# A change to a kernel

A Trainium2 kernel in raw Bass. Each change is traced through the code before it is run; then its result is given, and at the end why.

## The inputs

From the reference program:

~~~python
D_MODEL = 1024
BATCH = 1
SEQ = 4096
DEPTH = 1
DEC_BATCH = 1
DEC_SEQ = 64
PAST_LEN = 4096
CHUNK = 64
RET_HEADS = 4
RET_DK = D_MODEL // 8
RET_DV = D_MODEL // 8
RET_WIDTH = RET_HEADS * RET_DV
ATT_HEAD_DIM = 64
ATT_Q_HEADS = (D_MODEL // 2) // ATT_HEAD_DIM
ATT_KV_HEADS = 2
ATT_GROUP = ATT_Q_HEADS // ATT_KV_HEADS
ATT_WIDTH = ATT_Q_HEADS * ATT_HEAD_DIM
WINDOW = 128
MIX_WIDTH = RET_WIDTH + ATT_WIDTH
IN_WIDTH = (2 * RET_HEADS * RET_DK + RET_HEADS * RET_DV + RET_WIDTH
            + ATT_WIDTH + 2 * ATT_KV_HEADS * ATT_HEAD_DIM + ATT_WIDTH)
ROPE_BASE = 10000.0
NORM_EPS = 1e-6
GN_EPS = 1e-5
kernel_name = "hymba_retention_swa_sink_stream_step"
_drawn_inputs = setup_inputs
def setup_inputs(seed: int = 0) -> dict:
    key = jax.random.key(seed)
    ks = jax.random.split(key, 16)
    f = jnp.float32
    D = D_MODEL
    x_prompt = jax.random.normal(ks[0], (BATCH, SEQ, D), f)
    x_sample = jax.random.normal(ks[1], (DEC_BATCH, DEC_SEQ, D), f)
    c_prompt = jax.random.normal(ks[2], (BATCH, D), f)
    c_sample = jax.random.normal(ks[3], (DEC_BATCH, D), f)
    state_ret = 0.5 * jax.random.normal(ks[4], (DEPTH, DEC_BATCH, RET_HEADS, RET_DK, RET_DV), f)
    cache_k = jax.random.normal(ks[5], (DEPTH, DEC_BATCH, WINDOW, ATT_KV_HEADS, ATT_HEAD_DIM), f)
    cache_v = jax.random.normal(ks[6], (DEPTH, DEC_BATCH, WINDOW, ATT_KV_HEADS, ATT_HEAD_DIM), f)
    norm_g = 1.0 + 0.02 * jax.random.normal(ks[7], (DEPTH, D), f)
    w_ada = 0.5 * jax.random.normal(ks[8], (DEPTH, D, 3 * D), f) * D ** -0.5
    b_ada = 0.01 * jax.random.normal(ks[9], (DEPTH, 3 * D), f)
    w_in = jax.random.normal(ks[10], (DEPTH, D, IN_WIDTH), f) * D ** -0.5
    sink = 0.5 * jax.random.normal(ks[11], (DEPTH, ATT_Q_HEADS), f)
    w_out = jax.random.normal(ks[12], (DEPTH, MIX_WIDTH, D), f) * MIX_WIDTH ** -0.5
    final_g = 1.0 + 0.02 * jax.random.normal(ks[13], (D,), f)
    return {"x_prompt": x_prompt, "x_sample": x_sample, "c_prompt": c_prompt, "c_sample": c_sample,
            "state_ret": state_ret, "cache_k": cache_k, "cache_v": cache_v,
            "norm_g": norm_g, "w_ada": w_ada, "b_ada": b_ada, "w_in": w_in, "sink": sink,
            "w_out": w_out, "final_g": final_g}
def setup_inputs(seed=0):
    import zlib
    import numpy as np
    out = dict(_drawn_inputs(seed))
    spreads = {}
    factors = {'sink': 38.765, 'final_g': 7.524}
    for name, (base, spread) in spreads.items():
        noise = np.random.default_rng([zlib.crc32(name.encode()), seed]).standard_normal(out[name].shape)
        drawn = base * np.exp(spread * noise) if base else spread * noise
        out[name] = __import__('jax').numpy.asarray(drawn.astype(out[name].dtype))
    for name, factor in factors.items():
        out[name] = (out[name] * factor).astype(out[name].dtype)
    return out
~~~

## The kernel

This version passes the check below. Parts that the changes do not touch are left out, as marked.

~~~python
from contextlib import ExitStack
import concourse.bass as bass
from concourse import mybir
F32 = mybir.dt.float32
F32R = mybir.dt.float32r
ALU = mybir.AluOpType
ACT = mybir.ActivationFunctionType
P = 128
D = 1024
KC = D // P
SEQ = 4096
NT = SEQ // P
SAMPLE = NT
HALF = P // 2
COLS = 512
RH = 4
DK = 128
HD = 64
QH = 8
IN_W = 3328
OFF_RQ, OFF_RK, OFF_RV, OFF_RG, OFF_AQ, OFF_KV, OFF_AG = 0, 512, 1024, 1536, 2048, 2560, 2816
KV = 256
# ... lines 23 to 25 left out
SCORE_SCALE = HD ** -0.5
MASKED = -1e30
def build_program(nc, x_prompt, x_sample, c_prompt, c_sample, state_ret, cache_k, cache_v, norm_g, w_ada,
# ... lines 29 to 32 left out
    with ctx:
        def sb(name, shape, dt=F32, where=ctx):
            return where.enter_context(nc.sbuf_tensor(name, shape, dt))
        def sem(name):
            return ctx.enter_context(nc.semaphore(name))
# ... lines 38 to 43 left out
        ident = sb("ident", [P, P])
# ... lines 45 to 53 left out
        zero = small[:, 25:26]
# ... lines 55 to 57 left out
        stage01 = sb("stage01", [P, 2, 2048], F32, phase_a)
# ... lines 59 to 86 left out
        h_scale = tiny_a[:, 108:124].rearrange("p (k c) -> p k c", c=2)
        h_shift = tiny_a[:, 124:140].rearrange("p (k c) -> p k c", c=2)
        mod_rows = s_t
        bias_rows = sb("bias_rows", [P, COLS], F32, phase_a)
# ... lines 91 to 111 stand in the diff
        mask = sb("mask", [P, 2, 2 * P])
        kv_cache = sb("kv_cache", [P, 3 * P])
        tiny_b = sb("tiny_b", [P, 64])
        neg_sink = tiny_b[:, 0:8]
        s_max = tiny_b[:, 8:16]
        s_bias = tiny_b[:, 16:24]
# ... lines 118 to 121 left out
        rden = tiny_b[:, 56:64]
# ... lines 123 to 125 left out
        bank = [ctx.enter_context(nc.psum_tensor(f"bank{i}", [P, COLS], F32)) for i in range(8)]
        za0, za1, xb0, xb1, qs_b, ky_b, out_b, upd_b = bank
        zb0, zb1, zb2, s0_b, s1_b, t0_b, t1_b, pv_b = bank
        c_loaded, mod_loaded, tab_loaded, state_loaded = (sem(n) for n in ("c_loaded", "mod_loaded", "tab_loaded", "state_loaded"))
        stage_loaded = [sem(f"stage{n}_loaded") for n in range(4)]
# ... lines 131 to 133 left out
        w_hi_done, w_lo_done, gate_rows, gate_stored, b_rows_loaded = (
            sem(n) for n in ("w_hi_done", "w_lo_done", "gate_rows", "gate_stored", "b_rows_loaded"))
        x_loaded, rope_loaded, h_stored, yr_stored = (sem(n) for n in ("x_loaded", "rope_loaded", "h_stored", "yr_stored"))
        ssq_done, rstd_mean, rstd_done, xn_done, x_transposed, h_done, hi_done, lo_done = (
            sem(n) for n in ("ssq_done", "rstd_mean", "rstd_done", "xn_done", "x_transposed", "h_done", "hi_done", "lo_done"))
        za_ready = sem("za_ready")
        zq_read, q_done, q_transposed, qt_done, zk_read, k_done, k_transposed, kt_done = (
            sem(n) for n in ("zq_read", "q_done", "q_transposed", "qt_done", "zk_read", "k_done", "k_transposed", "kt_done"))
        q_mul, k_mul = sem("q_mul"), sem("k_mul")
        vdec_done, v_done, rg_tanh, rg_done, s_ready, st_done, out_ready, upd_ready, state_done = (
            sem(n) for n in ("vdec_done", "v_done", "rg_tanh", "rg_done", "s_ready", "st_done", "out_ready",
                             "upd_ready", "state_done"))
        gn_stat_done, gn_mv_done, gn_var_done, gn_rstd_done, gn_done, yr_done, yr_transposed, yrt_done = (
            sem(n) for n in ("gn_stat_done", "gn_mv_done", "gn_var_done", "gn_rstd_done", "gn_done", "yr_done",
                             "yr_transposed", "yrt_done"))
        state_out = sem("state_out")
        fixed_loaded, hb_loaded, yr_loaded, cache_loaded, newer_loaded, kv_out = (
            sem(n) for n in ("fixed_loaded", "hb_loaded", "yr_loaded", "cache_loaded", "newer_loaded", "kv_out"))
# ... lines 152 to 165 stand in the diff
        fsq0_done, fsq_done, fsum_done, fmean_done, frstd_done, fin_done = (
            sem(n) for n in ("fsq0_done", "fsq_done", "fsum_done", "fmean_done", "frstd_done", "fin_done"))
        block = ctx.enter_context(nc.Block())
        def wait(eng, s, value):
            if not (isinstance(value, int) and value <= 0):
                eng.wait_ge(s, value)
        def heads(ap, n=RH):
# ... lines 173 to 178 stand in the diff
                   for g, off in enumerate((OFF_RQ, OFF_RK, OFF_RV, OFF_RG)) for s in range(2)]
        pieces += [("gate", w_ada_k[:, 2 * s:2 * s + 2, 2 * D:3 * D]) for s in range(4)]
        N_EARLY = len(pieces)
# ... lines 182 to 194 stand in the diff
        ada_no = {n: i for i, n in enumerate(n for n, p in enumerate(pieces) if p[0] in ("ada", "gate"))}
        def stage_view(n):
            ap = stages[slot_of[n]]
            if pieces[n][0] == "ada":
                return ap
            width = {"w": COLS, "gate": D, "kv": KV}[pieces[n][0]]
            return ap.rearrange("p (k n) -> p k n", n=width)
        def wait_piece_used(eng, n):
            if n in split_no:
                eng.wait_ge(w_lo_done, split_no[n] + 1)
            else:
                eng.wait_ge(ada_used, ada_no[n] + 1)
        def load_piece(eng, n):
# ... lines 208 to 214 stand in the diff
            if pieces[n][0] == "kv":
                return (wkvl if low else wkvh)[:, :, :]
            g, k = pieces[n][2:]
            return (wl if low else wh)[:, g, k:k + 4, :]
        def free_of_phase_a(eng, n):
            if n > N_EARLY:
                eng.wait_ge(za_ready, 4 * SAMPLE + pieces[n][2] + 1)
        def split_hi(act, n):
            arrived(act, n)
            free_of_phase_a(act, n)
            nc.scalar.activation(part_of(n, False), stage_view(n), ACT.Copy).then_inc(w_hi_done, 1)
        def split_lo(dve, n):
            dve.wait_ge(w_hi_done, split_no[n] + 1)
            nc.vector.tensor_tensor(part_of(n, True), stage_view(n), part_of(n, False).bitcast(F32),
                                    ALU.subtract).then_inc(w_lo_done, 1)
        FIRST_W, FIRST_GATE = KC, KC + 8
        def phase_tiles(eng, slot, last):
            slot(0, 0)
            slot(0, 1)
            with eng.Fori(1, NT // 2 - 1) as i:
                slot(i, 0)
                slot(i, 1)
            for t in range(NT - 2, last + 1):
                slot(t // 2, t % 2)
        def key_rows(rows, e):
            return rows[:, 0:2 * P].rearrange("p (g e d) -> p g e d", g=2, e=2)[:, :, e, :]
        def cached(rows, half, newer):
            at = slice(HALF * half, HALF * (half + 1))
# ... lines 243 to 248 stand in the diff
        def _(sp):
            for c, src in enumerate((c_prompt, c_sample)):
                sp.dma_start(c_in[:, c, :], src.rearrange("b (p k) -> (b p) k", k=KC)).then_inc(c_loaded, 16)
            sp.dma_start(ident[:, :], ident_tab).then_inc(c_loaded, 16)
# ... lines 253 to 255 left out
            with nc.allow_non_contiguous_dma(reason="a few short columns"):
                sp.dma_start(g_col, norm_g.rearrange("a (k p) -> (a p) k", p=P)).then_inc(mod_loaded, 16)
                sp.dma_start(b_col, b_ada[:, 0:2 * D].rearrange("a (k p) -> (a p) k", p=P)).then_inc(mod_loaded, 16)
# ... lines 259 to 262 left out
            sp.dma_start(qdec[:, :], qdec_tab.partition_broadcast(P)).then_inc(tab_loaded, 16)
# ... lines 264 to 273 left out
            def slot(i, u):
# ... lines 275 to 304 left out
                if static(i) and t == SAMPLE:
                    sp.wait_ge(state_done, NT)
                    sp.dma_start(ret_prompt.rearrange("h k v -> k h v"), heads(state[:, :])).then_inc(state_out, 16)
            phase_tiles(sp, slot, SAMPLE + 1)
            sp.wait_ge(state_done, NT + 1)
            sp.dma_start(ret_sample.rearrange("h k v -> k h v"), heads(state_s[:, :])).then_inc(state_out, 16)
# ... lines 311 to 314 left out
                load_piece(sp, n)
            sp.wait_ge(yr_stored, 16 * (SAMPLE + 1))
            sp.wait_ge(gate_stored, 32)
# ... lines 318 to 333 stand in the diff
                if not static(i) or t >= 2:
                    wait(sp, fin_done, t - 1)
                    if static(i) and t - 2 == SAMPLE:
# ... lines 337 to 342 stand in the diff
                        wait(sp, pv_ready, 2 * (t - 1))
                        wait(sp, v_shifted, t - 1)
                        for dst, src in cached(kv_rows[u], 0, 1):
                            sp.dma_start(dst, src).then_inc(newer_loaded, 16)
# ... lines 347 to 355 left out
                if static(i) and t in (NT - 1, SAMPLE):
                    sp.wait_ge(kv_done, t + 1)
# ... lines 358 to 368 left out
        def _(pool):
# ... lines 370 to 381 left out
            def slot(i, u):
# ... lines 383 to 385 left out
                if not static(i) or t >= 1:
                    wait(pool, gn_mv_done, t)
                    wait(pool, gn_done, t - 1)
                    nc.gpsimd.tensor_tensor(gn_var, gn_mv[:, :, 1], gn_eps, ALU.add).then_inc(gn_var_done, 1)
                    wait(pool, gn_var_done, t)
                    nc.gpsimd.tensor_tensor(gn_rstd, gn_var, neg_half[:, 0:4], ALU.pow).then_inc(gn_rstd_done, 1)
                if static(i) and t == NT - 2:
                    pool.wait_ge(xn_done, NT)
                    nc.gpsimd.memset(xt0[0:HALF, :], 0.0).then_inc(b_set, 1)
            pool.wait_ge(const_set, 2)
            prep(0, 0)
            phase_tiles(pool, slot, SAMPLE + 1)
# ... lines 398 to 404 stand in the diff
                front = not static(i) or t <= SAMPLE
# ... lines 406 to 414 stand in the diff
                        pool.wait_ge(cache_loaded, 6 * 16)
                        nc.gpsimd.tensor_copy(v_prev[:, :], kv_cache[:, 2 * P:3 * P]).then_inc(v_shifted, 1)
                    else:
                        nc.gpsimd.tensor_tensor(v_prev[:, :], kv_rows[1 - u][:, 2 * P:3 * P], zero.to_broadcast([P, P]),
                                                ALU.add).then_inc(v_shifted, 1)
                if static(i) and t == SAMPLE:
                    pool.wait_ge(y_stored[0], 16 * (NT // 2))
                    nc.gpsimd.memset(xt0[0:HALF, :], 0.0).then_inc(b_set, 1)
                if back:
                    xr = xts[1 - u]
                    wait(pool, xb_loaded[1 - u], 16 * (i + u))
                    wait(pool, o0_read, t)
                    nc.gpsimd.tensor_tensor(xr[:, 0:COLS], xr[:, 0:COLS], o_part[:, :], ALU.add).then_inc(x0_added, 1)
                    wait(pool, o1_read, t)
                    nc.gpsimd.tensor_tensor(xr[:, COLS:D], xr[:, COLS:D], o_part1[:, :], ALU.add).then_inc(x1_added, 1)
                    wait(pool, fsq_done, t)
                    wait(pool, fin_done, t - 1)
                    nc.gpsimd.tensor_tensor(meansq, ssq[:, 0:1], ssq[:, 1:2], ALU.add).then_inc(fsum_done, 1)
# ... lines 433 to 438 left out
        def _(act):
# ... lines 440 to 447 left out
            def modulate(i, u, sample=False):
# ... lines 449 to 456 left out
                for k in range(KC):
                    src = (xb0 if k < 4 else xb1)[:, (k % 4) * P + lo:(k % 4 + 1) * P]
                    last = nc.scalar.activation(hf[:, k, lo:P], src, ACT.Identity, bias=h_shift[:, k, c:c + 1],
                                                scale=h_scale[:, k, c:c + 1])
                last.then_inc(h_done, 1)
            def slot(i, u):
                t = 2 * i + u
                front = not static(i) or t <= SAMPLE
                back = not static(i) or t >= 1
# ... lines 466 to 496 left out
            def softmax(i, u, half):
                t = 2 * i + u
                n = 2 * t + half + 1
                wait(act, bias_done, n)
                for j in range(4):
                    h = 4 * half + j
                    nc.scalar.activation(s_row[:, j, :], s_row[:, j, :], ACT.Exp, bias=s_bias[:, h:h + 1],
                                         scale=SCORE_SCALE, accum_out=row_sum[:, h:h + 1])
                wait(act, sarg_done, n)
                nc.scalar.activation(sink_exp[:, 4 * half:4 * half + 4], sink_arg[:, 4 * half:4 * half + 4],
                                     ACT.Exp).then_inc(exp_done, 1)
            def p_out(i, u, half):
# ... lines 509 to 515 stand in the diff
                back = not static(i) or 1 <= t <= SAMPLE + 1
                prev = (i + (u - 1) // 2, (u + 1) % 2)
                if front:
                    wait(act, zb_ready, 3 * t + 1)
                    wait(act, pv_ready, 2 * (t - 1))
                    wait(act, v_shifted, t - 1)
                    lo = HALF if static(i) and t == SAMPLE else 0
                    keys = zb0[lo:P, 0:P].rearrange("p (g d) -> p g d", g=2).unsqueeze(2).to_broadcast([P - lo, 2, 2, HD])
                    nc.scalar.activation(kv_rows[u][lo:P, 0:2 * P].rearrange("p (g e d) -> p g e d", g=2, e=2), keys, ACT.Copy)
                    nc.scalar.activation(kv_rows[u][lo:P, 2 * P:3 * P], zb0[lo:P, P:2 * P], ACT.Copy).then_inc(kv_done, 1)
                if back:
                    softmax(*prev, 0)
# ... lines 528 to 534 stand in the diff
                if back:
                    p_out(*prev, 0)
# ... lines 537 to 559 stand in the diff
                    wait(act, ag_done, t + 1 if front else t)
                    wait(act, fsum_done, t - 1)
                    nc.scalar.activation(zb2[:, :], xr[:, 0:COLS], ACT.Square, scale=D ** -0.5, accum_out=ssq[:, 0:1]).then_inc(fsq0_done, 1)
                    wait(act, x1_added, t)
                    wait(act, fsq0_done, t)
                    nc.scalar.activation(zb2[:, :], xr[:, COLS:D], ACT.Square, scale=D ** -0.5, accum_out=ssq[:, 1:2]).then_inc(fsq_done, 1)
            phase_tiles(act, slot_b, SAMPLE + 1)
        @block.vector
        def _(dve):
# ... lines 569 to 572 left out
            V.scalar_tensor_tensor(c_silu, tT, 1.0, cT, ALU.add, ALU.mult).then_inc(c_ready, 1)
            dve.wait_ge(c_ready, 1)
            V.tensor_scalar(c_silu, c_silu, 0.5, None, ALU.mult).then_inc(c_ready, 1)
# ... lines 576 to 597 left out
            def slot(i, u):
                t = 2 * i + u
                front = not static(i) or t <= SAMPLE
                back = not static(i) or t >= 1
# ... lines 602 to 614 left out
                if back:
# ... lines 616 to 624 left out
                    for h in range(RH):
                        cols = slice(h * DK, (h + 1) * DK)
                        last = V.scalar_tensor_tensor(st[:, cols], st[:, cols], GAMMA[h] ** P, upd_b[:, cols], ALU.mult, ALU.add)
# ... lines 628 to 633 left out
                    for h in range(RH):
                        cols = slice(h * DK, (h + 1) * DK)
# ... lines 636 to 669 left out
                if static(i) and t == 1:
                    dve.wait_ge(ada_used, KC + 4)
                    dve.wait_ge(b_rows_loaded, 32)
                    for j in range(2):
                        rows = slice(32 * j, 32 * j + 2)
                        last = V.tensor_tensor(bias_rows[rows, :], upd_b[rows, :], bias_rows[rows, :], ALU.add)
# ... lines 676 to 685 left out
            for j in range(4):
                dst = (h_shift if j < 2 else h_scale)[:, 4 * (j % 2):4 * (j % 2) + 4, :]
                bias = b_col[:, 4 * j:4 * j + 4].unsqueeze(2).to_broadcast([P, 4, 2])
                last = V.tensor_tensor(dst, turned[:, :, 32 * j:32 * j + 2], bias, ALU.add)
            last.then_inc(mod_rows_out, 1)
            dve.wait_ge(mod_rows_out, 2)
            V.scalar_tensor_tensor(h_scale, h_scale, 1.0, g_col.unsqueeze(2).to_broadcast([P, KC, 2]), ALU.add,
                                   ALU.mult).then_inc(mod_ready, 1)
# ... lines 694 to 697 left out
            def split_hb(i, u):
# ... lines 699 to 702 left out
                wait(dve, bh_hi, t + 1)
                V.tensor_tensor(hl0[:, :, :], hf[:, :, :], hh0[:, :, :].bitcast(F32), ALU.subtract).then_inc(b_split, 1)
            split_lo(dve, N_EARLY)
            split_hb(0, 0)
# ... lines 707 to 713 stand in the diff
                t = 2 * i + u
                n = 2 * t + half + 1
                wait(dve, p_transposed, n - 1)
                wait(dve, sb_ready, n)
                wait(dve, sarg_done, n - 1)
                m = mask[:, 1 if static(i) and t == 0 else 0, :]
# ... lines 720 to 726 stand in the diff
                hs = slice(4 * half, 4 * half + 4)
                wait(dve, s_masked, n)
                wait(dve, exp_done, n - 2)
                V.scalar_tensor_tensor(s_bias[:, hs], s_max[:, hs], -SCORE_SCALE, neg_sink[:, hs], ALU.mult,
                                       ALU.min).then_inc(bias_done, 1)
                wait(dve, bias_done, n)
                V.tensor_tensor(sink_arg[:, hs], s_bias[:, hs], neg_sink[:, hs], ALU.subtract).then_inc(sarg_done, 1)
            def p_out(i, u, half):
# ... lines 735 to 741 stand in the diff
                V.scalar_tensor_tensor(xts[u][:, :], xts[u][:, :], rstd, fin_g[:, :], ALU.mult, ALU.mult).then_inc(fin_done, 1)
            def slot_b(i, u):
                t = 2 * i + u
                front = not static(i) or t <= SAMPLE
                back = not static(i) or 1 <= t <= SAMPLE + 1
                prev = (i + (u - 1) // 2, (u + 1) % 2)
                nxt = (i + (u + 1) // 2, (u + 1) % 2)
                if back:
                    mask_max(*prev, 0)
                if not static(i) or t >= 2:
                    final(i - 1, u)
                if static(i) and t == 0:
                    for n in range(N_EARLY + 5, len(pieces)):
                        split_lo(dve, n)
                if back:
# ... lines 757 to 786 stand in the diff
                    V.tensor_copy(yh[:, 0:4, :], yr_in[:, :, :]).then_inc(yr_hi, 1)
                    wait(dve, yr_hi, t + 1)
# ... lines 789 to 804 stand in the diff
            mm = nc.tensor.matmul
            def dense(out, xh, xl, weights, part=(0, 1, 2), chunks=range(KC), first=True, last=True):
                w_hi, w_lo = weights
                passes = [(xh, w_hi), (xh, w_lo), (xl, w_hi)]
                for n in part:
                    a, b = passes[n]
                    for k in chunks:
                        ins = mm(out, a[:, k, :], b[:, k, :], start=first and n == part[0] and k == chunks[0],
                                 stop=last and n == part[-1] and k == chunks[-1])
                return ins
            def group(g):
                return wh[:, g], wl[:, g]
# ... lines 817 to 837 left out
            def slot(i, u):
                t = 2 * i + u
                front = not static(i) or t <= SAMPLE
                back = not static(i) or t >= 1
# ... lines 842 to 905 left out
                if static(i) and t == 1:
                    pe.wait_ge(state_done, 1)
                    for s in range(4):
                        n = FIRST_GATE + s
                        arrived(pe, n)
                        for kk in range(2):
                            for j in range(2):
                                last = mm(upd_b[32 * j:32 * j + 2, :], c_silu[:, 2 * s + kk, :],
                                          stage_view(n)[:, kk, j * COLS:(j + 1) * COLS], start=s == 0 and kk == 0,
                                          stop=s == 3 and kk == 1, tile_position=(0, 32 * j))
                        last.then_inc(ada_used, 1)
                    pe.wait_ge(gate_rows, 1)
            phase_tiles(pe, slot, SAMPLE + 1)
            def scores(i, u, half):
# ... lines 920 to 933 stand in the diff
                wait(pe, exp_done, 2 * t + half + 1)
# ... lines 935 to 943 stand in the diff
                t = 2 * i + u
                wait(pe, pt0_done, 2 * t + half + 1)
# ... lines 946 to 958 stand in the diff
                front = not static(i) or t <= SAMPLE
                back = not static(i) or t >= 1
                prev = (i + (u - 1) // 2, (u + 1) % 2)
                if front:
                    wait(pe, b_split, t + 1)
                    wait(pe, o0_read, t - 1)
                    if static(i) and t == 0:
                        pe.wait_ge(w_lo_done, 9)
                        pe.wait_ge(v_done, SAMPLE + 1)
                    dense(zb0[:, 0:KV], hh0, hl0, (wkvh, wkvl)).then_inc(zb_ready, 1)
                if back:
                    scores(*prev, 0)
                if front:
                    wait(pe, o1_read, t - 1)
                    if static(i) and t == 0:
                        pe.wait_ge(w_lo_done, 11)
                        pe.wait_ge(rg_done, SAMPLE + 1)
                    dense(zb1[:, :], hh0, hl0, group(0)).then_inc(zb_ready, 1)
                if back:
                    turn_p(*prev, 0)
                    scores(*prev, 1)
                if front:
                    wait(pe, ag_done, t)
                    wait(pe, fsq_done, t - 1)
                    if static(i) and t == 0:
                        pe.wait_ge(w_lo_done, 13)
                    dense(zb2[:, :], hh0, hl0, group(1), part=(0,), last=False)
                if back:
                    weigh(*prev, 0)
                if front:
                    dense(zb2[:, :], hh0, hl0, group(1), part=(1, 2), first=False).then_inc(zb_ready, 1)
                if back:
                    turn_p(*prev, 1)
                    wait(pe, yr_split, t)
                    wait(pe, kv_done, t + 1 if front else t)
# ... lines 994 to 1022 stand in the diff
                    wait(pe, ya_lo, t)
                    dense(zb0[:, :], yh, yl, group(2), chunks=range(4, 8), first=False).then_inc(o0_ready, 1)
                    dense(zb1[:, :], yh, yl, group(3), chunks=range(4, 8), first=False).then_inc(o1_ready, 1)
            phase_tiles(pe, slot_b, SAMPLE + 1)
def tables():
# ... lines 1028 to 1030 left out
    row = np.arange((NT + 1) * P).astype(f)
# ... lines 1032 to 1034 left out
    rope = np.concatenate([cos, -sin, sin], axis=1).astype(f).reshape(NT + 1, P, 192)
# ... lines 1036 to 1072 left out
~~~

## The check

Each version is built for the chip and then run in the instruction-level simulator with its race detector on. The run must end, and the outputs must be finite and agree with the reference within bounds. A version can fail by a data race, a semaphore race, a deadlock, NaN or inf, wrong values, a read of memory that it has not written, or a refusal by the build. The simulator fills memory that was never written with NaN and refuses most reads of bytes that still belong to an earlier tile.

## Change 1, to the kernel above

~~~diff
--- before.py
+++ after.py
@@ -91,21 +91,22 @@
         phase_a.close()
         wkvh = sb("wkvh", [P, KC, KV], F32R)
         wkvl = sb("wkvl", [P, KC, KV], F32R)
-        p_t = sb("p_t", [P, 8, P])
+        p_t = sb("p_t", [P, 2, 4, P])
         s_row = sb("s_row", [P, 4, 2 * P])
         o_part = sb("o_part", [P, COLS])
-        ya_row = sb("ya_row", [P, COLS])
-        gate_s = sb("gate_s", [P, D])
-        gate_p = sb("gate_p", [P, D])
+        gate_t = sb("gate_t", [P, COLS])
+        ya_f = sb("ya_f", [P, COLS])
+        out_gate = sb("out_gate", [P, D])
         xt1 = sb("xt1", [P, D])
         yr_in = sb("yr_in", [P, 4, P])
         yh = sb("yh", [P, KC, P], F32R)
         yl = sb("yl", [P, KC, P], F32R)
-        aq_row = sb("aq_row", [P, COLS])
+        aq_row = sb("aq_row", [P, QH, 2, HD], F32R)
         kv_rows = [sb(f"kv_row{u}", [P, 3 * P]) for u in range(2)]
         v_prev = sb("v_prev", [P, P])
-        aq_t = sb("aq_t", [P, 4, P])
-        ak_t = sb("ak_t", [P, 2, 2 * P])
+        aq_t = sb("aq_t", [P, QH, P], F32R)
+        ak_h = sb("ak_h", [P, 2, 2 * P], F32R)
+        ak_l = sb("ak_l", [P, 2, 2 * P], F32R)
         a_gates = [sb(f"a_gate{u}", [P, COLS]) for u in range(2)]
         o_part1 = sb("o_part1", [P, COLS])
         fin_g = sb("fin_g", [P, D])
@@ -152,14 +153,16 @@
         xb_loaded = [sem(f"xb{u}_loaded") for u in range(2)]
         y_stored = [sem(f"y{u}_stored") for u in range(2)]
         b_set, b_split, bh_hi, zb_ready = (sem(n) for n in ("b_set", "b_split", "bh_hi", "zb_ready"))
-        kv_done, aq_done, qk_transposed, aqt_done, akt_done, k_shifted, v_shifted = (
-            sem(n) for n in ("kv_done", "aq_done", "qk_transposed", "aqt_done", "akt_done", "k_shifted", "v_shifted"))
+        kv_done, aq_hi, aq_lo, qk_transposed, aqt_done, ak_hi, ak_lo, k_shifted, v_shifted = (
+            sem(n) for n in ("kv_done", "aq_hi", "aq_lo", "qk_transposed", "aqt_done", "ak_hi", "ak_lo", "k_shifted",
+                             "v_shifted"))
         sb_ready, s_masked, bias_done, sarg_done, exp_done, p_transposed, pt0_done, pt1_done, pv_ready = (
             sem(n) for n in ("sb_ready", "s_masked", "bias_done", "sarg_done", "exp_done", "p_transposed", "pt0_done",
                              "pt1_done", "pv_ready"))
-        ag_tanh, ag_done, den_done, rden_done, pv_scaled, ya_done, ya_transposed, ya_hi, ya_lo = (
-            sem(n) for n in ("ag_tanh", "ag_done", "den_done", "rden_done", "pv_scaled", "ya_done", "ya_transposed",
+        ag_tanh, ag_done, den_done, rden_done, gate_scaled, gate_turned, ya_done, ya_hi, ya_lo = (
+            sem(n) for n in ("ag_tanh", "ag_done", "den_done", "rden_done", "gate_scaled", "gate_turned", "ya_done",
                              "ya_hi", "ya_lo"))
+        gate_out = sem("gate_out")
         yr_hi, yr_split, yr_used, o0_ready, o1_ready, o0_read, o1_read, x0_added, x1_added = (
             sem(n) for n in ("yr_hi", "yr_split", "yr_used", "o0_ready", "o1_ready", "o0_read", "o1_read", "x0_added",
                              "x1_added"))
@@ -173,6 +176,7 @@
             return ap.rearrange("p (h d) -> p h d", h=n)
         w_in_k = w_in.rearrange("(k p) n -> p k n", p=P)
         w_out_k = w_out.rearrange("(k p) n -> p k n", p=P)
+        w_out_a = [w_out[COLS + g * KV:COLS + (g + 1) * KV, :].rearrange("(j d) n -> d j n", d=HD) for g in range(2)]
         w_ada_k = w_ada.rearrange("(p k) n -> p k n", k=KC)
         pieces = [("ada", w_ada_k[:, k, 0:2 * D]) for k in range(KC)]
         pieces += [("w", w_in_k[:, 4 * s:4 * s + 4, off:off + COLS], g, 4 * s)
@@ -182,13 +186,14 @@
         pieces += [("kv", w_in_k[:, :, OFF_KV:OFF_KV + KV])]
         pieces += [("w", w_in_k[:, 4 * s:4 * s + 4, off:off + COLS], g, 4 * s)
                    for g, off in ((0, OFF_AQ), (1, OFF_AG)) for s in range(2)]
-        pieces += [("w", w_out_k[:, 4 * s:4 * s + 4, off:off + COLS], g, 4 * s)
-                   for g, off in ((2, 0), (3, COLS)) for s in range(2)]
+        for g, off in ((2, 0), (3, COLS)):
+            pieces += [("w", w_out_k[:, 0:4, off:off + COLS], g, 0)]
+            pieces += [("w", [w[:, :, off:off + COLS] for w in w_out_a], g, 4)]
         slot_of, turn_of, turns = [], [], [0] * 4
         for n in range(len(pieces)):
             s = n % 4 if n < N_EARLY else n % 2
             slot_of.append(s)
-            turns[s] += 1
+            turns[s] += len(pieces[n][1]) if isinstance(pieces[n][1], list) else 1
             turn_of.append(turns[s])
         split_pieces = [n for n, p in enumerate(pieces) if p[0] in ("w", "kv")]
         split_no = {n: i for i, n in enumerate(split_pieces)}
@@ -208,7 +213,11 @@
             before = [m for m in range(n) if slot_of[m] == slot_of[n]]
             if before:
                 wait_piece_used(eng, before[-1])
-            eng.dma_start(stage_view(n), pieces[n][1]).then_inc(stage_loaded[slot_of[n]], 16)
+            if isinstance(pieces[n][1], list):
+                for g, src in enumerate(pieces[n][1]):
+                    eng.dma_start(stage_view(n)[g * HD:(g + 1) * HD], src).then_inc(stage_loaded[slot_of[n]], 16)
+            else:
+                eng.dma_start(stage_view(n), pieces[n][1]).then_inc(stage_loaded[slot_of[n]], 16)
         def arrived(eng, n):
             eng.wait_ge(stage_loaded[slot_of[n]], 16 * turn_of[n])
         def part_of(n, low):
@@ -243,6 +252,8 @@
             of = slice(HALF * newer, HALF * (newer + 1))
             keys = cache_k[of, :].rearrange("p (g d) -> p g d", g=2)
             return [(key_rows(rows, e)[at], keys) for e in range(2)] + [(rows[at, 2 * P:3 * P], cache_v[of, :])]
+        def by_pairs(ap):
+            return ap.rearrange("p (g j d) -> p j g d", g=2, j=4)
         def static(i):
             return isinstance(i, int)
         @block.sync
@@ -318,16 +329,17 @@
             sp.wait_ge(state_out, 32)
             sp.wait_ge(yr_done, SAMPLE + 1)
             sp.dma_start(mask[:, :, :], mask_tab).then_inc(fixed_loaded, 16)
-            sp.dma_start(neg_sink, sink.partition_broadcast(P)).then_inc(fixed_loaded, 16)
-            sp.dma_start(gate_p[:, :], gate_dram[0:1, :].partition_broadcast(P)).then_inc(fixed_loaded, 16)
+            with nc.allow_non_contiguous_dma(reason="eight sinks, in the heads' order of the pairs"):
+                for g in range(2):
+                    sp.dma_start(neg_sink.rearrange("p (j g) -> p j g", g=2)[:, :, g],
+                                 sink[:, 4 * g:4 * g + 4].partition_broadcast(P)).then_inc(fixed_loaded, 16)
+            sp.dma_start(out_gate[:, :], gate_dram[0:1, :].partition_broadcast(P)).then_inc(fixed_loaded, 16)
             sp.dma_start(fin_g[:, :], final_g.partition_broadcast(P)).then_inc(fixed_loaded, 16)
             for n in range(N_EARLY + 5, len(pieces)):
                 load_piece(sp, n)
             for half in range(2):
                 for dst, src in cached(kv_cache, half, 0):
                     sp.dma_start(dst, src).then_inc(cache_loaded, 16)
-            sp.wait_ge(w_lo_done, len(split_pieces))
-            sp.dma_start(gate_s[:, :], gate_dram[1:2, :].partition_broadcast(P)).then_inc(fixed_loaded, 16)
             def slot_b(i, u):
                 t = 2 * i + u
                 front = not static(i) or t <= SAMPLE
@@ -337,6 +349,9 @@
                         sp.dma_start(y_sample, xts[u][HALF:P, :]).then_inc(y_stored[u], 16)
                     else:
                         sp.dma_start(y_prompt[bass.ts(t - 2, P), :], xts[u][:, :]).then_inc(y_stored[u], 16)
+                if static(i) and t == SAMPLE + 1:
+                    sp.wait_ge(o1_read, NT)
+                    sp.dma_start(out_gate[:, :], gate_dram[1:2, :].partition_broadcast(P)).then_inc(fixed_loaded, 16)
                 if front:
                     wait(sp, y_stored[u], 16 * i)
                     if static(i) and t == SAMPLE:
@@ -398,7 +413,9 @@
             pool.wait_ge(yr_stored, 16 * (SAMPLE + 1))
             pool.wait_ge(yr_done, SAMPLE + 1)
             pool.wait_ge(state_out, 32)
-            nc.gpsimd.memset(ak_t[:, :, 0:P], 0.0)
+            for ak in (ak_h, ak_l):
+                nc.gpsimd.tensor_tensor(ak[:, :, 0:P], zero.unsqueeze(1).to_broadcast([P, 2, P]),
+                                        zero.unsqueeze(1).to_broadcast([P, 2, P]), ALU.add)
             nc.gpsimd.memset(v_prev[:, :], 0.0).then_inc(b_set, 1)
             def slot_b(i, u):
                 t = 2 * i + u
@@ -406,9 +423,12 @@
                 back = not static(i) or 1 <= t <= SAMPLE + 1
                 if front and (not static(i) or 1 <= t < SAMPLE):
                     wait(pool, sb_ready, 2 * t)
-                    wait(pool, akt_done, t)
-                    nc.gpsimd.tensor_tensor(ak_t[:, :, 0:P], ak_t[:, :, P:2 * P],
-                                            zero.unsqueeze(1).to_broadcast([P, 2, P]), ALU.add).then_inc(k_shifted, 1)
+                    wait(pool, ak_hi, t)
+                    wait(pool, ak_lo, t)
+                    for ak in (ak_h, ak_l):
+                        last = nc.gpsimd.tensor_tensor(ak[:, :, 0:P], ak[:, :, P:2 * P].bitcast(F32),
+                                                       zero.unsqueeze(1).to_broadcast([P, 2, P]), ALU.add)
+                    last.then_inc(k_shifted, 1)
                 if front and (not static(i) or t >= 1):
                     wait(pool, pv_ready, 2 * t)
                     if static(i) and t == SAMPLE:
@@ -509,7 +529,7 @@
                 t = 2 * i + u
                 wait(act, p_transposed, 2 * t + half + 1)
                 wait(act, pv_ready, 2 * t + half)
-                nc.scalar.activation(p_t[:, 0:4, :].rearrange("p b r -> p (b r)"), t0_b[:, :], ACT.Copy).then_inc(pt0_done, 1)
+                nc.scalar.activation(p_t[:, 0].rearrange("p b r -> p (b r)"), t0_b[:, :], ACT.Copy).then_inc(pt0_done, 1)
             def slot_b(i, u):
                 t = 2 * i + u
                 front = not static(i) or t <= SAMPLE
@@ -528,7 +548,9 @@
                 if front:
                     wait(act, zb_ready, 3 * t + 2)
                     wait(act, qk_transposed, t)
-                    nc.scalar.activation(aq_row[:, :], zb1[:, :], ACT.Copy).then_inc(aq_done, 1)
+                    wait(act, aqt_done, t)
+                    nc.scalar.activation(aq_row[:, :, 0, :].rearrange("p (j g) d -> p j g d", g=2), by_pairs(zb1[:, :]),
+                                         ACT.Copy).then_inc(aq_hi, 1)
                 if static(i) and t == 0:
                     for n in range(N_EARLY + 5, len(pieces)):
                         split_hi(act, n)
@@ -537,23 +559,27 @@
                     softmax(*prev, 1)
                 if front:
                     wait(act, zb_ready, 3 * t + 3)
-                    wait(act, ya_done, t - 1)
-                    nc.scalar.activation(a_gates[u][:, :], zb2[:, :], ACT.Tanh, scale=0.5).then_inc(ag_tanh, 1)
+                    wait(act, gate_turned, t - 1)
+                    nc.scalar.activation(a_gates[u][:, :].rearrange("p (j g d) -> p j g d", j=4, g=2), by_pairs(zb2[:, :]),
+                                         ACT.Tanh, scale=0.5).then_inc(ag_tanh, 1)
                 if back:
                     p_out(*prev, 1)
-                    wait(act, ya_transposed, t)
+                    wait(act, ya_done, t)
                     wait(act, o1_ready, t - 1)
-                    nc.scalar.activation(yh[:, 4:8, :].rearrange("p k r -> p (k r)"), s0_b[:, :], ACT.Copy).then_inc(ya_hi, 1)
+                    nc.scalar.activation(yh[:, 4:8, :].rearrange("p k r -> p (k r)"), ya_f[:, :], ACT.Copy).then_inc(ya_hi, 1)
                 if front:
                     wait(act, qk_transposed, t + 1)
                     wait(act, sb_ready, 2 * t)
-                    nc.scalar.activation(aq_t[:, :, :].rearrange("p k r -> p (k r)"), t0_b[:, :], ACT.Copy).then_inc(aqt_done, 1)
+                    for b, src in enumerate((t0_b, t1_b)):
+                        last = nc.scalar.activation(aq_t[:, 4 * b:4 * b + 4, :].rearrange("p k r -> p (k r)"), src[:, :],
+                                                    ACT.Copy)
+                    last.then_inc(aqt_done, 1)
                     if static(i) and t == SAMPLE:
-                        nc.scalar.activation(ak_t[:, :, 0:P], t1_b[:, 2 * P:4 * P].rearrange("p (g r) -> p g r", g=2), ACT.Copy)
+                        nc.scalar.activation(ak_h[:, :, 0:P], s1_b[:, 2 * P:4 * P].rearrange("p (g r) -> p g r", g=2), ACT.Copy)
                     else:
                         wait(act, k_shifted, t)
-                    nc.scalar.activation(ak_t[:, :, P:2 * P], t1_b[:, 0:2 * P].rearrange("p (g r) -> p g r", g=2),
-                                         ACT.Copy).then_inc(akt_done, 1)
+                    nc.scalar.activation(ak_h[:, :, P:2 * P], s1_b[:, 0:2 * P].rearrange("p (g r) -> p g r", g=2),
+                                         ACT.Copy).then_inc(ak_hi, 1)
                 if back:
                     xr = xts[1 - u]
                     wait(act, x0_added, t)
@@ -707,7 +733,7 @@
             for n in range(N_EARLY + 1, N_EARLY + 5):
                 split_lo(dve, n)
             dve.wait_ge(b_set, 2)
-            dve.wait_ge(fixed_loaded, 64)
+            dve.wait_ge(fixed_loaded, 80)
             V.tensor_scalar(neg_sink, neg_sink, -1.0, None, ALU.mult).then_inc(const_set, 1)
             dve.wait_ge(const_set, 3)
             def mask_max(i, u, half):
@@ -720,7 +746,7 @@
                 V.memset(spare, 0.0)
                 for j in range(4):
                     h = 4 * half + j
-                    src = (s1_b if j % 2 else s0_b)[:, (j // 2) * 256:(j // 2 + 1) * 256]
+                    src = (s0_b, s1_b)[j // 2][:, (j % 2) * 2 * P:(j % 2 + 1) * 2 * P]
                     last = V.tensor_tensor_reduce(out=s_row[:, j, :], in0=src, in1=m, scale=1.0, scalar=MASKED,
                                                   op0=ALU.add, op1=ALU.max, accum_out=s_max[:, h:h + 1])
                 last.then_inc(s_masked, 1)
@@ -735,7 +761,7 @@
                 t = 2 * i + u
                 wait(dve, p_transposed, 2 * t + half + 1)
                 wait(dve, pv_ready, 2 * t + half)
-                V.tensor_copy(p_t[:, 4:8, :].rearrange("p b r -> p (b r)"), t1_b[:, :]).then_inc(pt1_done, 1)
+                V.tensor_copy(p_t[:, 1].rearrange("p b r -> p (b r)"), t1_b[:, :]).then_inc(pt1_done, 1)
             def final(i, u):
                 t = 2 * i + u
                 wait(dve, frstd_done, t + 1)
@@ -757,30 +783,49 @@
                     p_out(*prev, 0)
                     mask_max(*prev, 1)
                 if front:
+                    wait(dve, aq_hi, t + 1)
+                    V.tensor_tensor(aq_row[:, :, 1, :].rearrange("p (j g) d -> p j g d", g=2), by_pairs(zb1[:, :]),
+                                    aq_row[:, :, 0, :].rearrange("p (j g) d -> p j g d", g=2).bitcast(F32),
+                                    ALU.subtract).then_inc(aq_lo, 1)
                     wait(dve, ag_tanh, t + 1)
-                    V.scalar_tensor_tensor(a_gates[u][:, :], a_gates[u][:, :], 1.0, zb2[:, :], ALU.add,
-                                           ALU.mult).then_inc(ag_done, 1)
-                if back:
-                    p_out(*prev, 1)
+                    for g in range(2):
+                        ag = a_gates[u][:, :].rearrange("p (j g d) -> p j g d", j=4, g=2)[:, :, g, :]
+                        last = V.scalar_tensor_tensor(ag, ag, 1.0, heads(zb2[:, g * KV:(g + 1) * KV]), ALU.add, ALU.mult)
+                    last.then_inc(ag_done, 1)
+                if back:
                     wait(dve, exp_done, 2 * t)
-                    wait(dve, pv_scaled, t - 1)
+                    wait(dve, gate_scaled, t - 1)
                     V.tensor_tensor(den, row_sum, sink_exp, ALU.add).then_inc(den_done, 1)
                     wait(dve, den_done, t)
                     V.reciprocal(rden, den).then_inc(rden_done, 1)
                     wait(dve, rden_done, t)
-                    wait(dve, pv_ready, 2 * t)
-                    wait(dve, ya_transposed, t - 1)
-                    V.tensor_tensor(heads(ya_row[:, :], QH), heads(pv_b[:, :], QH),
-                                    rden.unsqueeze(2).to_broadcast([P, QH, HD]), ALU.mult).then_inc(pv_scaled, 1)
-                    wait(dve, pv_scaled, t)
-                    V.scalar_tensor_tensor(ya_row[:, :], ya_row[:, :], 0.5, a_gates[1 - u][:, :], ALU.mult,
-                                           ALU.mult).then_inc(ya_done, 1)
+                    wait(dve, ag_done, t)
+                    V.scalar_tensor_tensor(heads(a_gates[1 - u][:, :], QH), heads(a_gates[1 - u][:, :], QH), 0.5,
+                                           rden.unsqueeze(2).to_broadcast([P, QH, HD]), ALU.mult,
+                                           ALU.mult).then_inc(gate_scaled, 1)
+                    p_out(*prev, 1)
                 if not static(i) or t + 1 <= SAMPLE:
                     split_hb(*nxt)
                 if back:
+                    wait(dve, gate_turned, t)
+                    wait(dve, pv_ready, 2 * t)
+                    wait(dve, ya_hi, t - 1)
+                    wait(dve, ya_lo, t - 1)
+                    V.tensor_copy(gate_t[:, :], s0_b[:, :]).then_inc(gate_out, 1)
+                    wait(dve, gate_out, t)
+                    V.tensor_tensor(ya_f[:, :], pv_b[:, :], gate_t[:, :], ALU.mult).then_inc(ya_done, 1)
                     wait(dve, ya_hi, t)
-                    V.tensor_tensor(yl[:, 4:8, :].rearrange("p k r -> p (k r)"), s0_b[:, :],
+                    wait(dve, ya_done, t)
+                    V.tensor_tensor(yl[:, 4:8, :].rearrange("p k r -> p (k r)"), ya_f[:, :],
                                     yh[:, 4:8, :].rearrange("p k r -> p (k r)").bitcast(F32), ALU.subtract).then_inc(ya_lo, 1)
+                if front:
+                    wait(dve, ak_hi, t + 1)
+                    wait(dve, k_shifted, min(t, SAMPLE - 1) if static(i) else t)
+                    if static(i) and t == SAMPLE:
+                        V.tensor_tensor(ak_l[:, :, 0:P], s1_b[:, 2 * P:4 * P].rearrange("p (g r) -> p g r", g=2),
+                                        ak_h[:, :, 0:P].bitcast(F32), ALU.subtract)
+                    V.tensor_tensor(ak_l[:, :, P:2 * P], s1_b[:, 0:2 * P].rearrange("p (g r) -> p g r", g=2),
+                                    ak_h[:, :, P:2 * P].bitcast(F32), ALU.subtract).then_inc(ak_lo, 1)
                 if front:
                     wait(dve, yr_loaded, 16 * (t + 1))
                     wait(dve, yr_used, t)
@@ -789,16 +834,13 @@
                     V.tensor_tensor(yl[:, 0:4, :], yr_in[:, :, :], yh[:, 0:4, :].bitcast(F32), ALU.subtract).then_inc(yr_split, 1)
                 if back:
                     if static(i) and t == SAMPLE + 1:
-                        dve.wait_ge(fixed_loaded, 80)
-                        gate = gate_s
-                    else:
-                        gate = gate_p
+                        dve.wait_ge(fixed_loaded, 96)
                     wait(dve, o0_ready, t)
                     wait(dve, x0_added, t - 1)
-                    V.tensor_tensor(o_part[:, :], zb0[:, :], gate[:, 0:COLS], ALU.mult).then_inc(o0_read, 1)
+                    V.tensor_tensor(o_part[:, :], zb0[:, :], out_gate[:, 0:COLS], ALU.mult).then_inc(o0_read, 1)
                     wait(dve, o1_ready, t)
                     wait(dve, x1_added, t - 1)
-                    V.tensor_tensor(o_part1[:, :], zb1[:, :], gate[:, COLS:D], ALU.mult).then_inc(o1_read, 1)
+                    V.tensor_tensor(o_part1[:, :], zb1[:, :], out_gate[:, COLS:D], ALU.mult).then_inc(o1_read, 1)
             phase_tiles(dve, slot_b, SAMPLE + 2)
         @block.tensor
         def _(pe):
@@ -920,14 +962,15 @@
                 t = 2 * i + u
                 if half == 0:
                     wait(pe, aqt_done, t + 1)
-                    wait(pe, akt_done, t + 1)
-                    wait(pe, ya_lo, t)
+                    wait(pe, ak_hi, t + 1)
+                    wait(pe, ak_lo, t + 1)
+                    wait(pe, gate_out, t)
                 wait(pe, s_masked, 2 * t + half)
                 for j in range(4):
-                    h = 4 * half + j
-                    rows = slice(HD * (h % 2), HD * (h % 2) + HD)
-                    last = mm((s1_b if j % 2 else s0_b)[:, (j // 2) * 256:(j // 2 + 1) * 256], aq_t[rows, h // 2, :],
-                              ak_t[rows, half, :], start=True, stop=True)
+                    dst = (s0_b, s1_b)[j // 2][:, (j % 2) * 2 * P:(j % 2 + 1) * 2 * P]
+                    q = aq_t[:, 4 * half + j, :]
+                    mm(dst, q, ak_h[:, j % 2, :], start=True, stop=False)
+                    last = mm(dst, q, ak_l[:, j % 2, :], start=False, stop=True)
                 last.then_inc(sb_ready, 1)
             def turn_p(i, u, half):
                 t = 2 * i + u
@@ -935,9 +978,9 @@
                 wait(pe, pt0_done, 2 * t + half)
                 wait(pe, pt1_done, 2 * t + half)
                 for j in range(4):
+                    at = 2 * (j % 2) + j // 2
                     for s in range(2):
-                        b = 2 * j + s
-                        last = nc.tensor.transpose((t0_b if b < 4 else t1_b)[:, (b % 4) * P:(b % 4 + 1) * P],
+                        last = nc.tensor.transpose((t0_b, t1_b)[s][:, at * P:(at + 1) * P],
                                                    s_row[:, j, s * P:(s + 1) * P], ident[:, :])
                 last.then_inc(p_transposed, 1)
             def weigh(i, u, half):
@@ -946,13 +989,13 @@
                 wait(pe, pt1_done, 2 * t + half + 1)
                 if half == 0:
                     wait(pe, v_shifted, t)
-                    wait(pe, pv_scaled, t)
-                for j in range(4):
-                    h = 4 * half + j
-                    dst = pv_b[:, h * HD:(h + 1) * HD]
-                    mm(dst, p_t[:, 2 * j, :], v_prev[:, half * HD:(half + 1) * HD], start=True, stop=False)
-                    last = mm(dst, p_t[:, 2 * j + 1, :], kv_rows[u][:, 2 * P + half * HD:2 * P + (half + 1) * HD],
-                              start=False, stop=True)
+                    wait(pe, ya_done, t)
+                for s in range(2):
+                    for g in range(2):
+                        cols = slice(g * HD, (g + 1) * HD)
+                        v = v_prev[:, cols] if s == 0 else kv_rows[u][:, 2 * P + g * HD:2 * P + (g + 1) * HD]
+                        last = mm(pv_b[cols, half * 2 * P:(half + 1) * 2 * P], v, p_t[:, s, 2 * g:2 * g + 2, :],
+                                  start=s == 0, stop=s == 1, tile_position=(0, g * HD))
                 last.then_inc(pv_ready, 1)
             def slot_b(i, u):
                 t = 2 * i + u
@@ -994,29 +1037,33 @@
                     if static(i) and t == 1:
                         pe.wait_ge(w_lo_done, len(split_pieces))
                     dense(zb0[:, :], yh, yl, group(2), chunks=range(4), last=False)
-                    weigh(*prev, 1)
-                    wait(pe, aq_done, t + 1 if front else t)
-                    dense(zb1[:, :], yh, yl, group(3), chunks=range(4), last=False).then_inc(yr_used, 1)
-                    wait(pe, ya_done, t)
+                    wait(pe, gate_scaled, t)
                     wait(pe, s_masked, 2 * t)
                     for b in range(4):
-                        last = nc.tensor.transpose(s0_b[:, b * P:(b + 1) * P], ya_row[:, b * P:(b + 1) * P], ident[:, :])
-                    last.then_inc(ya_transposed, 1)
-                if front:
-                    wait(pe, aq_done, t + 1)
+                        last = nc.tensor.transpose(s0_b[:, b * P:(b + 1) * P], a_gates[1 - u][:, b * P:(b + 1) * P], ident[:, :])
+                    last.then_inc(gate_turned, 1)
+                    weigh(*prev, 1)
+                    wait(pe, aq_lo, t + 1 if front else t)
+                    dense(zb1[:, :], yh, yl, group(3), chunks=range(4), last=False).then_inc(yr_used, 1)
+                if front:
+                    wait(pe, aq_hi, t + 1)
+                    wait(pe, aq_lo, t + 1)
                     wait(pe, kv_done, t + 1)
                     wait(pe, pt0_done, 2 * t)
                     wait(pe, pt1_done, 2 * t)
-                    for b in range(4):
-                        nc.tensor.transpose(t0_b[:, b * P:(b + 1) * P], aq_row[:, b * P:(b + 1) * P], ident[:, :])
+                    for h in range(QH):
+                        nc.tensor.transpose((t0_b, t1_b)[h // 4][:, (h % 4) * P:(h % 4 + 1) * P],
+                                            aq_row[:, h, :, :].rearrange("p e d -> p (e d)").bitcast(F32), ident[:, :])
                     sources = [kv_rows[u]]
                     if static(i) and t == SAMPLE:
                         pe.wait_ge(cache_loaded, 6 * 16)
                         pe.wait_ge(newer_loaded, 3 * 16)
                         sources.append(kv_cache)
+                    wait(pe, s_masked, 2 * t)
+                    wait(pe, ak_lo, t)
                     for s, src in enumerate(sources):
                         for g in range(2):
-                            last = nc.tensor.transpose(t1_b[:, (2 * s + g) * P:(2 * s + g + 1) * P],
+                            last = nc.tensor.transpose(s1_b[:, (2 * s + g) * P:(2 * s + g + 1) * P],
                                                        src[:, g * P:(g + 1) * P], ident[:, :])
                     last.then_inc(qk_transposed, 1)
                 if back:
~~~

### Trace

1. Hunks in order.
 - Allocations: `p_t` reshaped; `ya_row`, `gate_s`, `gate_p` removed; `gate_t`, `ya_f`, `out_gate` added; `aq_row`, `aq_t` doubled; `ak_t` split into `ak_h`, `ak_l`.
 - Semaphores renamed: `aq_hi/aq_lo`, `ak_hi/ak_lo`, `gate_scaled/gate_turned/gate_out`.
 - `w_out_a`; list pieces; turns +2 for a list; two DMAs per list piece.
 - SP: sinks by two strided DMAs, one `out_gate`, reloaded at t = SAMPLE+1; the `w_lo_done` wait goes.
 - Pool: zeroing and shift of both key halves.
 - ACT: q in pairs, gate in pairs, `ya_f` copy, two `aq_t` copies, keys from `s1_b`.
 - DVE: 80/96 counts, score bank order, `aq_lo`, gate scaling, `ya_f`, `ak_lo`, one gate.
 - PE: scores by two passes, turned P order, `weigh` into two column tiles, gate transposes into `s0_b`, keys into `s1_b`.

2. Head order. `by_pairs` sends head 4g+j to place 2j+g. The sinks go to `[:, :, g]` from `sink[:, 4*g:4*g+4]`, the same order. In `turn_p`, local j = 0..3 gives at = 0, 2, 1, 3, so `p_t[:, s, 2*g:2*g+2]` holds both heads of group g. `weigh` puts them at partitions 64g and columns 256·half; `w_out_a` puts row (g, j, d) at partition 64g+d, chunk j. The products agree.

3. Do the scores add up? `aq_t[:, h]` holds high rows 0-63 and low rows 64-127, and the keys are stored twice over e. The two matmuls give (qh+ql)·kh + (qh+ql)·kl, with start on the first only. Correct.

4. PSUM in `weigh`. s=0 opens g=0 (quadrants 0, 1) and g=1 (quadrants 2, 3); s=1 adds. The Trainium skill's PSUM page states that groups in different quadrants of one bank are independent. Half 1's start clears bits but not half 0's data. Closed.

5. Stage counts. A list piece adds 32 to its slot's semaphore, and `turn_of` adds 2, so `arrived` asks for the full sum. The next load in that slot waits on `w_lo_done`. Closed.

6. Bank reuse in slot t. The gate transposes wait for `s_masked` 2t and `gate_scaled` t. DVE's read gives `gate_out` t, and tile t's scores (run in slot t+1) wait for exactly that. Keys enter `s1_b` after `s_masked` 2t and `ak_lo` t; DVE's `ak_l` read waits `ak_hi`, so ACT and DVE do not read the bank together. Tile t's scores wait `ak_hi` and `ak_lo` t+1. `pv_b` is rewritten after `ya_done` t-1 in slot t, the count left by slot t-1. These hold at t = 1, 2, a middle trip and 33.

7. Could the new order lock? In slot t DVE needs `aq_hi` t+1 and `ag_tanh` t+1, which rest on PE work before `turn_p(prev, 1)`. Then `gate_scaled`, then `p_out(prev, 1)`, then `gate_turned` and `pv_ready` 2t, the last two of which PE reaches after `gate_scaled`. `ak_hi` t+1 follows `qk_transposed` t+1, which needs `aq_lo` t+1, already given. `k_shifted` stops at SAMPLE-1, and DVE's `min` matches. No cycle in the printed lines.

8. Gate reload. At t = SAMPLE+1, SP waits `o1_read` NT = 32, the slot of the last prompt tile; DVE then waits 96 = six DMAs. Correct for the reload itself.

9. The first load of `out_gate`, and the removed wait `sp.wait_ge(w_lo_done, len(split_pieces))`. What was it for? `gate_dram` is already complete after `gate_stored` 32, so the source did not need it. The likely reason is the destination's bytes: `stage01` is opened on `phase_a`, and `phase_a.close()` precedes `wkvh`, so phase B tensors reuse its addresses while pieces from N_EARLY on still pass through it (N_EARLY = 8+8+4 = 20, slots n % 2; the line that builds `stages` is left out, but the name says slots 0 and 1).

10. Where is `stage01`? It takes 2·2048·4 = 16 KiB. Old offsets after the close: `wkvh` 0-8 KiB, `wkvl` 8-16, `p_t` 16-20, `s_row` 20-24, `o_part` 24-26, `ya_row` 26-28, `gate_s` 28-32, `gate_p` 32-36. `wkvh` and `wkvl` are written while slots 0 and 1 hold weights, so `stage01` should begin at 16 KiB or later. `gate_s`, alone among the gates, waited for the last split; `gate_p` was loaded before the w_out pieces with no such wait. Both fit a `stage01` at 16-32 KiB, and the five tensors in that span total exactly 16 KiB. Lines 55 to 57, which fix the start, are left out; this is an inference from the waits.

11. New offsets: `p_t` 16-20, `s_row` 20-24, `o_part` 24-26, `gate_t` 26-28, `ya_f` 28-30, `out_gate` 30-34. So `out_gate[:, 0:512]` lies on the last 2 KiB of `stage01[:, 1]`, the k = 3 chunk of slot 1.

12. By hand: SP issues the `out_gate` load after the phase A waits (`yr_stored`, `gate_stored`, `state_out`, `yr_done`). None of those printed waits names a split of piece 23, which uses slot 1 (23 % 2). Then `load_piece` for n = 25, slot 1, waits `w_lo_done` of piece 23 and starts its DMAs. Nothing on SP waits `fixed_loaded` in between, and the Trainium skill's DMA page says two DMAs through the same engine are not ordered. Two DMAs write the same bytes unordered, and the gate load may also land under the ACT and DVE reads of piece 23.

13. Even in the kindly order, pieces 25 and 27 overwrite the gate's first 512 columns with w_out weights, and DVE reads them from slot 1 on for `o_part`: a second fault behind the race.

14. Remaining places. `p_t`, `s_row`, `gate_t` and `ya_f` are first written in slot 1, after DVE's splits at t = 0. `ya_f` times `gate_t` takes one PSUM input. Pool touches SBUF only. `aq_row` low is written after `aq_hi`, and PE turns it after `aq_lo`. The moving operand of `weigh` is 3-D against a 2-D output of equal count; the Trainium skill does not say whether the builder minds.

15. Weighing: arithmetic, counts and bank waits hold. The fault is the unguarded load of `out_gate` into bytes that appear to be still staging weights. The detector would meet unordered accesses before the output comparison shows wrong values. The forecast is a data race, subject to the layout inferred in step 10.

Verdict before the run: it fails with a data race (chance of passing: 23 in 100).

### Result

The version failed with a data race.

~~~text
RaceCondition: Single-core race (core 0)
WRITE(out_gate) without proper synchronization with prior op READ(stage01) which is Activation instruction #444, but this WRITE is only synchronized with Activation instructions through #443. The current op is SDMA packets on HWDGE queue of SP (qSPDynamicHW) engines 0,1,2,3,4,5,6,7,8,9,10,11,12,13,14,15 (#176 on engine 0).
Prior Instruction I-887 : ACT Activation wait:S[za_ready]>=130 out=[dt.float32r@wh_set+4096:[[16384, 128], [1, 2048]]] in=[dt.float32@stage01_set+2048:[[4096, 128], [1, 2048]], 0, 1, 0] func=ActivationFunctionType.Copy  update:S[w_hi_done]++1
Current Instruction I-234 :  SP DMACopy out=[dt.float32@out_gate_set:[[1024, 128], [1, 1024]]] in=[dt.float32@gate_scratch_set:[[0, 128], [1, 1024]]] queue=qSPDynamicHW mode=Copy oob_is_err=True cce_op=AluOpType.bypass single_packet=False ant_dge_precooked=True  update:S[fixed_loaded]+=16
~~~

## Trying a fix

Steps 11 and 12 found it: the message's WRITE(out_gate) by SP's DMA meets ACT's READ(stage01) of piece 23 at offset 2048, waiting for `za_ready` 130. A repair must move `out_gate` off staging; waiting for the last split would starve DVE's `fixed_loaded` 80.

~~~diff
--- before.py
+++ after.py
@@ -97,4 +97,5 @@
         gate_t = sb("gate_t", [P, COLS])
         ya_f = sb("ya_f", [P, COLS])
+        o_part1 = sb("o_part1", [P, COLS])
         out_gate = sb("out_gate", [P, D])
         xt1 = sb("xt1", [P, D])
@@ -109,5 +110,4 @@
         ak_l = sb("ak_l", [P, 2, 2 * P], F32R)
         a_gates = [sb(f"a_gate{u}", [P, COLS]) for u in range(2)]
-        o_part1 = sb("o_part1", [P, COLS])
         fin_g = sb("fin_g", [P, D])
         mask = sb("mask", [P, 2, 2 * P])
~~~

`o_part1` fills the last 2 KiB, likely 30-32 KiB, and `out_gate` moves to 32-36 KiB, the old place of `gate_p`. DVE first writes `o_part1` in slot 1, after its last split. The space total and semaphore counts stay. SP's later loads also lost the removed wait, but `xt1` and `yr_in` return to their old offsets, likely clear of staging. A second, hidden fault in the new attention order is the main risk; a pass is likely. Chance of passing: 80 in 100.

The patched version passed the check.

The pass bears out the move: `out_gate` is clear of the staging bytes, with no wait or count changed. It cures the fault and gives up no part of the change. The offsets 30-32 and 32-36 KiB, counted from `wkvh`, follow from the printed sizes; that `stage01` ends by 32 KiB on that scale rests on left-out lines 55 to 57, and the pass fits it. The try's "must" is too strong: `out_gate` could also be loaded after the last split, as `gate_s` was, if DVE waited `fixed_loaded` 64 first and 80 only before it first reads the gate; that was not run. The hunks of the new attention order passed together, none alone, and the patched version was not run on a chip.

## Why change 1 failed

The deciding rule comes from the message and the code: a DMA write needs a wait that covers the earlier readers of its bytes on other engines. Before the change, `gate_s` apparently held those bytes, and `sp.wait_ge(w_lo_done, len(split_pieces))` guarded its load. A chip would be harmed: the gate's DMA can overwrite weights of piece 23 that ACT and DVE have not read yet, and pieces 25 and 27 are loaded over the gate as well.

The trace in hindsight. The forecast was right. Steps 9 to 12 decided it, down to piece 23. Step 10's start of `stage01` rested on left-out lines 55 to 57; the message confirms the overlap, and a 2 KiB shift clearing it fits the layout.

Step 14 is false in "`ya_f` times `gate_t`": the operands are `pv_b` and `gate_t`, and `ya_f` is the output. One PSUM input remains true. Step 12's "its DMAs" is a single DMA, since piece 25 is not a list; the two unordered writes are that DMA and the gate's load.

Step 13's second fault was not seen, since the race ended the run first; the patched version does not have it, as `out_gate` no longer overlaps slot 1. Its pass also settles step 14's doubt about the 3-D operand in `weigh`, for the build and simulator only.

To carry over. When a change adds, removes, resizes or reorders tensors allocated after a scope is closed, recompute which of them lie on a buffer of that scope still in use, and check that the first write into each, by a DMA or an engine, is ordered after the buffer's last use of the bytes they share. A removed wait that its DMA's source did not need may have guarded the destination's bytes.
